# A change to a kernel

A Trainium2 kernel in Tile. Each change is traced through the code before it is run; then its result is given, and at the end why.

## The inputs

From the reference program:

~~~python
D_MODEL = 1024
BATCH = 1
SEQ = 1024
DEPTH = 2
N_EVEN = (DEPTH + 1) // 2
N_ODD = DEPTH // 2
RMS_EPS = 1e-6
A_WIDTH = D_MODEL
A_HEAD_DIM = 64
A_HEADS = A_WIDTH // A_HEAD_DIM
A_PATTERNS = ((128, 1), (512, 4), (2048, 16))
A_BLOCK = 128
B_WIDTH = D_MODEL
B_EXPAND = 128
B_HEADS = B_WIDTH // B_EXPAND
B_HEAD_DIM = B_WIDTH // B_HEADS
B_CHUNK = 64
EVEN_SIZES = (A_WIDTH, A_WIDTH, A_WIDTH, A_WIDTH, B_WIDTH, B_WIDTH, B_WIDTH, B_WIDTH)
EVEN_IN = sum(EVEN_SIZES)
EVEN_MIX = A_WIDTH + B_WIDTH
C_HEAD_K = 128
C_HEAD_V = 128
C_K_HEADS = D_MODEL // C_HEAD_K
C_V_HEADS = 2 * C_K_HEADS
C_KEY_WIDTH = C_K_HEADS * C_HEAD_K
C_VAL_WIDTH = C_V_HEADS * C_HEAD_V
C_CONV = 4
C_CHUNK = 64
C_CONV_CH = 2 * C_KEY_WIDTH + C_VAL_WIDTH
ODD_SIZES = (C_CONV_CH, C_VAL_WIDTH, C_V_HEADS, C_V_HEADS)
ODD_IN = sum(ODD_SIZES)
kernel_name = 'hybrid_dilated_hgrn2_gdn_trunk'
_drawn_inputs = setup_inputs
def setup_inputs(seed: int = 0) -> dict:
    key = jax.random.key(seed)
    ks = jax.random.split(key, 16)
    f32 = jnp.float32
    nrm = lambda k, shp, sc: jax.random.normal(k, shp, f32) * sc
    dt = jnp.exp(jax.random.uniform(ks[10], (N_ODD, C_V_HEADS), f32, math.log(1e-3), math.log(1e-1)))
    return {
        'x': nrm(ks[0], (BATCH, SEQ, D_MODEL), 1.0),
        'norm_w': 1.0 + nrm(ks[1], (DEPTH, D_MODEL), 0.02),
        'final_norm_w': 1.0 + nrm(ks[2], (D_MODEL,), 0.02),
        'even_w_in': nrm(ks[3], (N_EVEN, D_MODEL, EVEN_IN), D_MODEL ** -0.5),
        'even_w_out': nrm(ks[4], (N_EVEN, EVEN_MIX, D_MODEL), EVEN_MIX ** -0.5),
        'hgrn_lb_logits': nrm(ks[5], (N_EVEN, B_HEADS * B_EXPAND), 0.1),
        'hgrn_norm_w': 1.0 + nrm(ks[6], (N_EVEN, B_HEAD_DIM), 0.02),
        'odd_w_in': nrm(ks[7], (N_ODD, D_MODEL, ODD_IN), D_MODEL ** -0.5),
        'odd_conv_w': nrm(ks[8], (N_ODD, C_CONV, C_CONV_CH), C_CONV ** -0.5),
        'odd_dt_bias': jnp.log(jnp.expm1(dt)),
        'odd_a_log': jnp.log(jax.random.uniform(ks[9], (N_ODD, C_V_HEADS), f32, 1.0, 16.0)),
        'odd_norm_w': 1.0 + nrm(ks[11], (N_ODD, C_HEAD_V), 0.02),
        'odd_w_out': nrm(ks[12], (N_ODD, C_VAL_WIDTH, D_MODEL), C_VAL_WIDTH ** -0.5),
    }
def setup_inputs(seed=0):
    import zlib
    import numpy as np
    out = dict(_drawn_inputs(seed))
    spreads = {}
    factors = {'final_norm_w': 2.783, 'hgrn_norm_w': 5.788, 'odd_norm_w': 5.654}
    for name, (base, spread) in spreads.items():
        noise = np.random.default_rng([zlib.crc32(name.encode()), seed]).standard_normal(out[name].shape)
        drawn = base * np.exp(spread * noise) if base else spread * noise
        out[name] = jnp.asarray(drawn.astype(out[name].dtype))
    for name, factor in factors.items():
        out[name] = (out[name] * factor).astype(out[name].dtype)
    return out
~~~

## The kernel

This version passes the check below. Parts that the changes do not touch are left out, as marked.

~~~python
from contextlib import ExitStack
import numpy as np
import concourse.bass as bass
import concourse.tile as tile
from concourse import mybir
from concourse._compat import with_exitstack
F32 = mybir.dt.float32
F32R = mybir.dt.float32r
BF16 = mybir.dt.bfloat16
I32 = mybir.dt.int32
AF = mybir.ActivationFunctionType
ALU = mybir.AluOpType
PSUM = bass.MemoryType.PSUM
DRAM = bass.MemoryType.DRAM
P = 128
D = 1024
T = 1024
NT = T // P
KC = D // P
EPS = 1e-6
NW = 7
NFAR = 6
WG = 32 * NFAR + 256
C_ID = 0
C_G = C_ID + 128
C_TRI = C_G + WG
C_MS = C_TRI + 128
C_MA = C_MS + 128
C_LV = C_MA + 128
C_ID32 = C_LV + 5 * 16
C_T0 = C_ID32 + 32
C_ALL = C_T0 + 512
# ... lines 33 to 37 left out
    def count(dist):
        cnt = np.zeros(dist.shape, np.int64)
        for window, dil in ((128, 1), (512, 4), (2048, 16)):
            cnt += (dist >= 0) & (dist <= window) & (dist % dil == 0)
        return np.where(cnt > 0, 8.0 * np.log(np.maximum(cnt, 1)), -1e30)
    for n in range(NFAR):
        key = np.arange(32)[None, :] * 4 + a[:, None]
# ... lines 45 to 62 left out
def trunk_kernel(ctx: ExitStack, tc: tile.TileContext, x, ew, ewo, ow, owab, owo, nw, fnw, lbl, hnw,
# ... lines 64 to 66 left out
    cp = ctx.enter_context(tc.tile_pool(name="cp", bufs=1))
    wp = ctx.enter_context(tc.tile_pool(name="wp", bufs=3))
    hp = ctx.enter_context(tc.tile_pool(name="hp", bufs=1))
    dp = ctx.enter_context(tc.tile_pool(name="dp", bufs=1, space=DRAM))
    pp = ctx.enter_context(tc.tile_pool(name="pp", bufs=1, space=PSUM))
    BANKS = {"pj": 2, "a": 2, "b": 2, "c": 1, "d": 1}
    def bank(tag, shape, name):
        return pp.tile(shape, F32, name=name, tag=tag, bufs=BANKS[tag])
    ident = cp.tile([P, 128], F32, name="ident")
    epsc = cp.tile([P, 1], F32, name="epsc")
    dve.memset(epsc, EPS)
    def load_row(dst, row):
        nc.sync.dma_start(dst, bass.AP(tensor=row.tensor, offset=row.offset, ap=[[0, P], [1, row.shape[-1]]]))
# ... lines 80 to 84 left out
    def cut(src, hi, lo, name):
        raw = wp.tile([P, 512], F32, name=f"raw{name}", tag="raw", bufs=2)
        nc.sync.dma_start(raw, src)
        act.copy(hi, raw)
        dve.tensor_tensor(lo, raw, hi.bitcast(F32), op=ALU.subtract)
    def load_unit():
        i, (src, n) = next(queue, (0, (None, 0)))
        if src is owab:
            raw = wp.tile([P, KC * 32], F32, name="wab", tag="lo", bufs=NW)
# ... lines 94 to 96 left out
        for g in range(n):
            hi = wp.tile([P, 512], F32R, name=f"w{i}_hi{g}", tag="hi", bufs=NW)
            lo = wp.tile([P, 512], F32R, name=f"w{i}_lo{g}", tag="lo", bufs=NW)
# ... lines 100 to 102 left out
    ahead = []
    def unit(first=lambda: None):
        w = ahead.pop() if ahead else load_unit()
        first()
        ahead.append(load_unit())
        return w
    def by_k(w, n):
        m = 512 // n
        return [[z[:, k % m * n:k % m * n + n] for z in w[k // m]] for k in range(KC)]
    def mm3(ps, lh, ll, rh, rl, start, stop):
        pe.matmul(ps, lh, rh, start=start, stop=False)
        pe.matmul(ps, lh, rl, start=False, stop=False)
        pe.matmul(ps, ll, rh, start=False, stop=stop)
    def mix(main, fill, scale=1.0):
        debt = 0.0
        for need in main:
            debt += need * scale
            while debt > 0:
                did = next(fill, None)
                if did is None:
                    break
                debt -= did
    def blend(side, fill, scale=1.0):
        debt = 0.0
        for need, did in side:
            yield did
            debt += need * scale
            while debt > 0:
                did = next(fill, None)
                if did is None:
                    break
                debt -= did
                yield did
        yield from fill
    def drain(fill):
        for _ in fill:
            pass
    HN = {}
    def hn_tiles():
        for n in ("hi", "lo"):
            HN[n] = [hp.tile([P, 4, T], F32R, name=f"hn_{n}{i}", tag=f"{n}{i}") for i in range(2)]
    def hn(part, k, s):
        return HN[part][k // 4][:, k % 4, s]
    def rsqrt(y, x, tmp):
        dve.tensor_scalar(y.bitcast(I32), x.bitcast(I32), -0.5, 1597463007.0, op0=ALU.mult, op1=ALU.add)
        for _ in range(3):
            dve.scalar_tensor_tensor(tmp, x, -0.5, y, op0=ALU.mult, op1=ALU.mult)
            dve.tensor_tensor(tmp, tmp, y, op=ALU.mult)
            dve.scalar_tensor_tensor(y, tmp, 1.5, y, op0=ALU.add, op1=ALU.mult)
    def norm_stats(src, t, sm, scr, parts=1):
        ss = sm.tile([P, 2], F32, name=f"ss{t}", tag="ss", bufs=3)
# ... lines 154 to 159 left out
        sd = sm.tile([P, 1], F32, name=f"sd{t}", tag="sd", bufs=3)
        act.activation(sd, ss, AF.Sqrt, bias=epsc, scale=1.0 / D)
        rs = sm.tile([P, 1], F32, name=f"rs{t}", tag="rs", bufs=3)
        dve.reciprocal(rs, sd)
        return rs
    def norm_T(src, t, sm, nwb, xn):
        rs = norm_stats(src, t, sm, xn)
        dve.scalar_tensor_tensor(xn, src, rs, nwb, op0=ALU.mult, op1=ALU.mult)
        for h in range(2):
            ps = bank("a", [P, 4, 128], f"nt{t}_{h}")
            for c in range(4):
                pe.transpose(ps[:, c, :], xn[:, (4 * h + c) * 128:(4 * h + c + 1) * 128], ident)
            hi = HN["hi"][h][:, :, t * 128:(t + 1) * 128]
            act.copy(hi, ps)
            dve.tensor_tensor(HN["lo"][h][:, :, t * 128:(t + 1) * 128], ps, hi.bitcast(F32), op=ALU.subtract)
    def proj_cols(w, c, name, evac, halves=(0, 1), mid=None):
        w = by_k(w[2 * c:2 * c + 2], 128)
        for half in halves:
            ps = bank("pj", [P, 512], f"{name}_{half}")
            s = slice(half * 512, half * 512 + 512)
            for k, (hi, lo) in enumerate(w):
                mm3(ps, hi, lo, hn("hi", k, s), hn("lo", k, s), k == 0, k == KC - 1)
                if k == KC - 1:
                    if mid and half == 0:
                        mid()
                    evac(s, ps)
                if k % 2:
                    yield 1.3
    def proj_toks(w, name, evac, mid={}):
        w = by_k(w, 256)
        for t in range(NT):
            ps = bank("pj", [P, 256], f"{name}_{t}")
            s = slice(t * 128, t * 128 + 128)
            for k, (hi, lo) in enumerate(w):
                mm3(ps, hn("hi", k, s), hn("lo", k, s), hi, lo, k == 0, k == KC - 1)
                if k == KC - 1:
                    evac(t, ps)
                if k % 4 == 3:
                    yield 1.3
            if t in mid:
                mid[t]()
    def out_proj(groups, y_parts, hres, after, tags, lead=0.0):
        n_ = 0
        y = [y_parts(groups[0])]
        for g in groups:
            yh, yl = y.pop()
            w = unit(lambda: g < groups[-1] and y.append(y_parts(g + 1)))
            if lead and g == groups[0]:
                yield lead
            order = [(t, h) for t in range(NT) for h in range(2)]
            for t, half in order if g == 7 else sorted(order, key=lambda z: z[1]):
                s = slice(t * 128, t * 128 + 128)
                n = slice(half * 512, half * 512 + 512)
                ps = bank(tags[n_ % len(tags)], [P, 512], f"op{g}_{t}_{half}")
                n_ += 1
                for c in range(2):
                    mm3(ps, yh[c][:, s], yl[c][:, s], *w[2 * half + c], c == 0, c == 1)
                src, dst = hres(t, g)
                dve.tensor_tensor(dst[:, n], src[:, n], ps, op=ALU.add)
                if g == 7 and half:
                    after(t)
                yield 1.3
    def y_load(yh, yl, row):
        for c in range(2):
            for half in range(2):
                n = slice(half * 512, half * 512 + 512)
                cut(ymix[row + c * 128:row + c * 128 + 128, n], yh[c][:, n], yl[c][:, n], f"y{row}_{c}_{half}")
        return yh, yl
    def y_tile(tag, g):
        y = hp.tile([P, 2, 2, T], F32R, name=f"yp{tag}_{g}", tag=tag)
        return [y[:, 0, c, :] for c in range(2)], [y[:, 1, c, :] for c in range(2)]
    ymix = dp.tile([2 * D, T], F32, name="ymix")
    h1 = dp.tile([T, D], F32, name="h1")
    def even_layer(es):
        ep = es.enter_context(tc.tile_pool(name="ev", bufs=2))
        sm = es.enter_context(tc.tile_pool(name="evs", bufs=2))
        BIGS = {n: 2 for n in ("X0", "X1", "v", "sg", "y")}
        HGS = {"q": 2, "f": 2, "AT": 2, "tot": 2, "osb": 2, "kn": 1, "S": 1, "nwb": 1, "x": 2}
        WAY = {"nwb": 1, "yh": 2, "yl": 2, "xn": 2, "h4": 1, "h5": 1, "h6": 1, "h7": 1}
        pool_of = {}
        stage = ExitStack()
        def open_stage(name, tags=()):
            stage.close()
            p_ = stage.enter_context(tc.tile_pool(name=name, bufs=1))
            pool_of.clear()
            pool_of.update({t: (p_, n) for t, n in dict(tags).items()})
            pool_of.update({t: (ep, n) for t, n in BIGS.items()})
            return p_
        def big(tag, name, shape=(P, 1024), dt=F32):
            p_, n = pool_of[tag]
            return p_.tile(list(shape), dt, name=name, tag=tag, bufs=n)
        open_stage("hg", HGS)
        hn_tiles()
        xs = [big("osb", "x0")]
        warm = sm.tile([P, 2], F32, name="warm", bufs=1)
        act.activation(warm[:, 0:1], epsc, AF.Exp)
        nl = lbl.shape[0]
        lb, le, lm, ls, lb1 = (sm.tile([P, 8], F32, name=f"lb{i}", bufs=1) for i in range(5))
        lt = sm.tile([P, nl, 8], F32, name="lt", bufs=1)
# ... lines 259 to 285 left out
        masks = sm.tile([P, 5, 16], F32, name="lvm", bufs=1)
        nc.sync.dma_start(masks, cst[:, C_LV:C_LV + 80].rearrange("p (l c) -> p l c", l=5))
        id32 = sm.tile([P, 32], F32, name="id32", bufs=1)
        nc.sync.dma_start(id32, cst[:, C_ID32:C_ID32 + 32])
        hw = sm.tile([P, 1], F32, name="hw", bufs=1)
# ... lines 291 to 298 left out
            def ev_f(s, ps):
                act.activation(f[:, s], ps, AF.Sigmoid)
                act.activation(kt[:, s], ps, AF.Sigmoid, scale=-1.0)
# ... lines 302 to 311 left out
            def ev_v(t, ps):
                act.copy(v[:, t, :], ps[:, 0:128])
                act.activation(sg[:, t, :], ps[:, 128:256], AF.Sigmoid)
                dve.tensor_tensor(sg[:, t, :], ps[:, 128:256], sg[:, t, :], op=ALU.mult)
            yield from proj_toks(w, f"bi{b}", ev_v)
        INS = {}
        def hgrn_chain(b):
            q, qt, kt, f, v, sg = INS[b]
            AT = big("AT", f"AT{b}", (P, NT, 128))
            AD = sm.tile([P, NT, 32], F32, name=f"AD{b}", tag="ql")
# ... lines 322 to 386 left out
            S = big("S", f"bS{b}", (P, NT, 128))
# ... lines 388 to 399 left out
            ss = sm.tile([P, NT], F32, name=f"bss{b}", tag="bss")
            for h in range(2):
                ops = bank("b", [P, 4, 128], f"bops{b}_{h}")
                for c in range(4 * h, 4 * h + 4):
                    s = slice(c * 128, (c + 1) * 128)
                    pe.matmul(ops[:, c - 4 * h, :], AT[:, c, :], v[:, c, :], start=True, stop=c == 0)
                    if c:
                        pe.matmul(ops[:, c - 4 * h, :], qt[:, s], S[:, c - 1, :], start=False, stop=True)
                dve.tensor_copy(osb[:, 4 * h:4 * h + 4, :], ops)
                for c in range(4 * h, 4 * h + 4):
                    jk = sm.tile([P, 128], BF16, name=f"bj{b}_{c}", tag="bj")
                    act.activation(jk, ops[:, c - 4 * h, :], AF.Square, accum_out=ss[:, c:c + 1])
                yield 1.0
            sd = sm.tile([P, NT], F32, name=f"bsd{b}", tag="bsd")
            act.activation(sd, ss, AF.Sqrt, bias=epsc, scale=1.0 / 128)
            rs = sm.tile([P, NT], F32, name=f"brs{b}", tag="brs")
            dve.reciprocal(rs, sd)
            pool.tensor_tensor(sg, sg, rs[:, :, None].to_broadcast([P, NT, 128]), op=ALU.mult)
            pool.tensor_tensor(osb, osb, sg, op=ALU.mult)
            yield 7.0
            y = big("y", f"by{b}")
            for h in range(2):
                tp = bank("d", [P, 512], f"bt{b}_{h}")
                for c in range(4):
                    pe.transpose(tp[:, c * 128:(c + 1) * 128], osb[:, 4 * h + c, :], ident)
                act.activation(y[:, h * 512:h * 512 + 512], tp, AF.Copy, scale=hw)
            nc.sync.dma_start(ymix[D + b * 128:D + (b + 1) * 128, :], y)
        def attn_in(p):
            w = unit()
            q, k = big("X0", f"aq{p}"), big("X1", f"ak{p}")
            yield from proj_cols(w, 0, f"aq{p}", lambda s, ps: act.copy(q[:, s], ps))
            yield from proj_cols(w, 1, f"ak{p}", lambda s, ps: dve.tensor_copy(k[:, s], ps))
            w = unit()
            v = big("v", f"v{p}", (P, NT, 128))
            sg = big("sg", f"sg{p}", (P, NT, 128))
            INS[p] = [q, k, v, sg]
            def ev_v(t, ps):
                dve.tensor_copy(v[:, t, :], ps[:, 0:128])
                th = sm.tile([P, 128], F32, name=f"th{p}_{t}", tag="th")
                act.activation(th, ps[:, 128:256], AF.Tanh, scale=0.5)
                dve.scalar_tensor_tensor(sg[:, t, :], th, 1.0, ps[:, 128:256], op0=ALU.add, op1=ALU.mult)
            yield from proj_toks(w, f"av{p}", ev_v)
        def blocks(p):
            v = INS[p][2]
            V4 = at.tile([P, 4, NT, 128], F32, name=f"V4_{p}", tag="V4")
            for a in range(4):
                for b in range(4):
                    nc.sync.dma_start(V4[32 * a:32 * a + 32, b], v[32 * b:32 * b + 32])
            VF = at.tile([P, NFAR, 128], F32, name=f"VF{p}", tag="VF")
            vr = v.rearrange("(c a) t d -> a c t d", a=4)
            for a in range(4):
                nc.sync.dma_start(VF[32 * a:32 * a + 32], vr[a, :, 0:NFAR, :])
            return V4, VF
        def scores(p, i, den):
            q, k = INS[p][:2]
            qv = q.rearrange("p (t c a) -> p t a c", c=32, a=4)
            kv = k.rearrange("p (t c a) -> p t a c", c=32, a=4)
            far = max(i - 1, 0)
            w0 = WG - (256 + 32 * far if i else 128)
            n0 = 32 * NFAR if i else 32 * NFAR + 128
            S = [bank("a", [P, 512], f"S{p}_{i}_{e}") for e in range(2)]
            for a in range(4):
                r = slice(32 * a, 32 * a + 32)
                for e in range(2):
                    d = slice(64 * e, 64 * e + 64)
                    pe.matmul(S[e][r, n0:WG], qv[d, i, a, :], k[d, max(i - 1, 0) * 128:(i + 1) * 128], start=True, stop=True)
            for a in range(4):
                r = slice(32 * a, 32 * a + 32)
                for e in range(2 if far else 0):
                    d = slice(64 * e, 64 * e + 64)
                    pe.matmul(S[e][r, w0:n0], qv[d, i, a, :], kv[d, 0:far, a, :], start=True, stop=True)
            Pm = at.tile([P, 2, WG], F32, name=f"P{p}_{i}", tag="Pm", bufs=2)
            mx = sm.tile([P, 2], F32, name=f"mx{p}_{i}", tag="mx", bufs=3)
            for e in range(2):
                dve.tensor_tensor_reduce(Pm[:, e, w0:], S[e][:, w0:WG], G[:, w0:], 1.0, -3e38, op0=ALU.add, op1=ALU.max,
                                         accum_out=mx[:, e:e + 1])
            nmx = sm.tile([P, 2], F32, name=f"nm{p}_{i}", tag="nmx", bufs=3)
            dve.tensor_scalar(nmx, mx, -0.125, None, op0=ALU.mult)
            for e in range(2):
                act.activation(Pm[:, e, w0:], Pm[:, e, w0:], AF.Exp, bias=nmx[:, e:e + 1], scale=0.125,
                               accum_out=den[:, i, e:e + 1])
            return Pm, w0
        def turn(i, Pm, w0):
            dve.transpose(PB[:, :, i * WG + w0:(i + 1) * WG], Pm[:, :, w0:])
        def near(vb, o, j):
            n = 2 if j < NT - 1 else 1
            for b in range(4):
                s = j * WG + 32 * (NFAR + 4 + b)
                for a in range(4):
                    r = slice(32 * a, 32 * a + 32)
                    for e in range(2):
                        d = slice(64 * e, 64 * e + 64)
                        x = PB[r, e, s:s + 32]
                        if n == 2:
                            x = PB[r, e, s:s + 2 * (WG - 128)].rearrange("p (n x) -> p n x", n=2)[:, :, 0:32]
                        pe.matmul(o[a][d, 32 * j:32 * j + 32 * n], vb[0][r, b, j, d], x, start=j == 0 and b == 0,
                                  stop=False, skip_group_check=True)
        def distant(vb, o):
            for j in range(NFAR):
                s, n = (j + 2) * WG + 32 * (NFAR - 1), NFAR - j
                for a in range(4):
                    r = slice(32 * a, 32 * a + 32)
                    for e in range(2):
                        d = slice(64 * e, 64 * e + 64)
                        x = PB[r, e, s:s + n * (WG - 32)].rearrange("p (n x) -> p n x", n=n)[:, :, 0:32]
                        pe.matmul(o[a][d, 32 * (j + 2):256], vb[1][r, j, d], x, start=False, stop=j == NFAR - 1,
                                  skip_group_check=True)
        def weigh(p):
            sg, den = INS[p][3], DEN[p]
            rd = sm.tile([P, NT, 2], F32, name=f"rd{p}", tag="rd")
            rv = rd.rearrange("(c a) t e -> a c t e", a=4)
            for a in range(4):
                nc.sync.dma_start(rv[a], den[32 * a:32 * a + 32])
            dve.reciprocal(rd, rd)
            g = sg.rearrange("p t (e d) -> p t e d", e=2)
            pool.tensor_tensor(g, g, rd[:, :, :, None].to_broadcast([P, NT, 2, 64]), op=ALU.mult)
        def write(p):
            sg, o = INS[p][3], O[p]
            y = big("y", f"ay{p}")
            for h in range(2):
                tp = bank("a", [P, 512], f"gt{p}_{h}")
                for t in range(4):
                    pe.transpose(tp[:, t * 128:(t + 1) * 128], sg[:, 4 * h + t, :], ident)
                act.mul(y[:, h * 512:h * 512 + 512], tp, 0.5)
            yv = y.rearrange("p (t c a) -> p a t c", c=32, a=4)
            for a in range(4):
                dve.tensor_tensor(yv[:, a], o[a].rearrange("p (t c) -> p t c", c=32), yv[:, a], op=ALU.mult)
            nc.sync.dma_start(ymix[p * 128:(p + 1) * 128, :], y)
        def attn(p):
            DEN[p] = den = sm.tile([P, NT, 2], F32, name=f"den{p}", tag="den")
            for i in range(NT):
                if i == 2:
                    O[p] = [bank(t, [P, 256], f"o{p}_{n}") for n, t in enumerate("bbcd")]
                Pm, w0 = scores(p, i, den[:])
                if i > 1:
                    near(VB[p], O[p], i - 2)
                if i == 0 and p:
                    weigh(p - 1)
                yield 2.6
                if i == 0 and p:
                    rest(p - 1)
                if i == 1 and p:
                    write(p - 1)
                turn(i, Pm, w0)
                if i == 0:
                    VB[p] = blocks(p)
                yield 2.6
        def rest(p):
            near(VB[p], O[p], NT - 2)
            near(VB[p], O[p], NT - 1)
            distant(VB[p], O[p])
        DEN, O, VB = {}, {}, {}
        h, h2, ready = [], [], [0]
        def out_first(groups, tags, lead=0.0):
            if not h:
                lo = hp.tile([P, 4, D], F32, name="hres", tag="lo1")
                h.extend([big(n, f"hres{t}") for t, n in enumerate(("X0", "X1", "v", "sg"))] + [lo[:, t, :] for t in range(4)])
            yield from out_proj(groups, y_parts, hres, after, tags, lead)
        def hres(t, g):
            if g == 0:
                for n in range(ready[0], min(t + 3, NT)):
                    nc.sync.dma_start(h[n], x[n * 128:(n + 1) * 128, :])
                ready[0] = max(ready[0], min(t + 3, NT))
            if g >= 4 and not h2:
                h2.extend(h[:4] + [big(f"h{t}", f"hresb{t}") for t in range(4, 8)])
            return (h2 if g > 4 else h)[t], (h2 if g >= 4 else h)[t]
        def y_parts(g):
            if g < 7:
                r = y_load(*y_tile(("hi0", "hi1", "lo0")[g % 3], g), (g * 256 + D) % (2 * D))
                return r
            yh = [big("yh", f"yh{c}", dt=F32R) for c in range(2)]
            yl = [big("yl", f"yl{c}", dt=F32R) for c in range(2)]
            return y_load(yh, yl, D - 256)
        def after(t):
            if t == 0:
                hn_tiles()
                nwb1.append(big("nwb", "nwb1"))
                load_row(nwb1[0], nw[1])
            nc.sync.dma_start(h1[t * 128:(t + 1) * 128, :], h2[t])
            norm_T(h2[t], t, sm, nwb1[0], big("xn", f"xn1_{t}"))
        nwb1 = []
        drain(hgrn_in(0))
        for b in range(8):
            fill = hgrn_in(b + 1) if b < 7 else attn_in(0)
            mix(hgrn_chain(b), fill, 1.2)
            drain(fill)
        at = open_stage("at")
        G = at.tile([P, WG], F32, name="G")
        nc.sync.dma_start(G, cst[:, C_G:C_G + WG])
        PB = at.tile([P, 2, NT * WG + 192], F32, name="PB")
        with tc.manual_schedule(engines={mybir.EngineType.PE}):
            for p in range(8):
                fill = attn_in(p + 1) if p < 7 else out_first(range(4), ["pj"], 6.0)
                mix(attn(p), fill, 1.0)
                if p < 7:
                    drain(fill)
            weigh(7)
            rest(7)
            mix(iter([5.2]), fill)
            write(7)
            drain(fill)
        open_stage("wy", WAY)
        drain(out_first(range(4, 8), ["pj", "b"]))
# ... lines 603 to 605 left out
    gcd = dp.tile([P, 128], F32, name="gcd")
    def odd_layer(es):
        sp = es.enter_context(tc.tile_pool(name="od", bufs=1))
        gt = {n: sp.tile([P, NT, 16], F32, name=f"g_{n}") for n in ("beta", "gc", "ngc", "eg", "nbeg", "etl", "egl")}
        MS = sp.tile([P, 128], F32, name="MS")
        nc.sync.dma_start(MS, cst[:, C_MS:C_MS + 128])
        MA = sp.tile([P, 128], F32, name="MA")
        nc.sync.dma_start(MA, cst[:, C_MA:C_MA + 128])
        cws = sp.tile([P, 32, 4], F32, name="cws")
        nc.sync.dma_start(cws, cw)
        ow_ = sp.tile([P, 1], F32, name="onws")
        nc.sync.dma_start(ow_, onw)
        dve.tensor_scalar(ow_, ow_, 0.5, None, op0=ALU.mult)
        def gates():
            cs = sp.tile([P, 4, 128], F32, name="gcs_", tag="T64")
# ... lines 621 to 629 left out
            ab = sp.tile([P, T], F32, name="ab", tag="LpQ")
# ... lines 631 to 646 left out
            tmp = sp.tile([P, 6, NT, 16], F32, name="gtmp", tag="L", bufs=2)
# ... lines 648 to 676 left out
        KT, KN, SC, Q, BV, CQ, SS, VT, US = {}, {}, {}, {}, {}, {}, {}, {}, {}
        def conv(w, c, tile_no, name, dst, mid=None):
            ub = sp.tile([P, T + 3], F32, name=f"u{name}", tag="ub")
            dve.memset(ub[:, 0:3], 0.0)
            a = []
            def ev(s, ps):
                act.copy(ub[:, 3 + s.start:3 + s.stop], ps)
                if not a:
                    a.append(dst())
                act.activation(a[0][:, s], ub[:, 3 + s.start:3 + s.stop], AF.Copy, scale=cws[:, tile_no, 3:4])
                for i in range(3):
                    dve.scalar_tensor_tensor(a[0][:, s], ub[:, i + s.start:i + s.stop], cws[:, tile_no, i:i + 1], a[0][:, s],
                                             op0=ALU.mult, op1=ALU.add)
                act.activation(ub[:, s], a[0][:, s], AF.Tanh, scale=0.5)
                dve.scalar_tensor_tensor(a[0][:, s], ub[:, s], 1.0, a[0][:, s], op0=ALU.add, op1=ALU.mult)
            yield from proj_cols(w, c, f"p{name}", ev, mid=mid)
        def turn_qk(src, ss, name):
            tps = []
            for h in range(2):
                tp = bank("a", [P, 4, 128], f"{name}_{h}")
                for c in range(4):
                    pe.transpose(tp[:, c, :], src[:, (4 * h + c) * 128:(4 * h + c + 1) * 128], ident)
                for c in range(4):
                    jk = sp.tile([P, 128], BF16, name=f"j{name}_{h}_{c}", tag="jkq", bufs=2)
                    act.activation(jk, tp[:, c, :], AF.Square, accum_out=ss[:, 4 * h + c:4 * h + c + 1])
                tps.append(tp)
            return tps
        def k_tile(j):
            KT[j] = sp.tile([P, T], F32, name=f"kT{j}", tag="kT", bufs=3)
            return KT[j]
        def q_tile(j):
            Q[j] = sp.tile([P, T], F32, name=f"q{j}", tag="q", bufs=2)
            return Q[j]
        def turn_q(j):
            CQ[j] = sp.tile([P, NT], F32, name=f"cq{j}", tag="cq", bufs=3)
            ss = sp.tile([P, NT], F32, name=f"qss{j}", tag="qss", bufs=2)
            turn_qk(Q[j], ss, f"tq{j}")
            dve.tensor_scalar(CQ[j], ss, 4.0 * EPS, 128.0 * EPS, op0=ALU.add, op1=ALU.mult)
        def turn_k(j):
            ss = sp.tile([P, NT], F32, name=f"kss{j}", tag="kss", bufs=2)
            tps = turn_qk(KT[j], ss, f"tk{j}")
            rn = sp.tile([P, NT], F32, name=f"rn{j}", tag="rn", bufs=2)
            tm = sp.tile([P, NT], F32, name=f"rt{j}", tag="rt", bufs=2)
# ... lines 720 to 722 left out
            sc = SC[j] = sp.tile([P, 3, NT, 2], F32, name=f"sc{j}", tag="sc", bufs=3)
# ... lines 724 to 726 left out
            kn = KN[j] = sp.tile([P, NT, 128], F32, name=f"kn{j}", tag="kn", bufs=3)
            for h in range(2):
                (dve.tensor_copy if h else act.copy)(kn[:, 4 * h:4 * h + 4, :], tps[h])
        def v_tile(j, e):
            VT[e] = sp.tile([P, T], F32, name=f"vT{j}_{e}", tag="cv")
            return VT[e]
        def turn_v(j, e):
            if e == 0:
                BV[j] = sp.tile([P, NT, 2, 128], F32, name=f"bv{j}", tag="bv", bufs=2)
            for h in range(2):
                tp = bank("a", [P, 4, 128], f"tv{j}_{e}_{h}")
                for c in range(4):
                    pe.transpose(tp[:, c, :], VT[e][:, (4 * h + c) * 128:(4 * h + c + 1) * 128], ident)
                b_ = SC[j][:, 2, 4 * h:4 * h + 4, e:e + 1]
                dve.tensor_tensor(BV[j][:, 4 * h:4 * h + 4, e, :], tp, b_.to_broadcast([P, 4, 128]), op=ALU.mult)
        def proj(j):
            w = unit()
            yield from conv(w, 0, j, f"q{j}", lambda: q_tile(j), lambda: None if j else turn_k(0))
            if j < 7:
                yield from conv(w, 1, 9 + j, f"k{j + 1}", lambda: k_tile(j + 1), lambda: turn_q(j))
            w = unit()
            yield from conv(w, 0, 16 + 2 * j, f"v{j}_0", lambda: v_tile(j, 0), lambda: turn_k(j + 1) if j < 7 else turn_q(j))
            yield from conv(w, 1, 17 + 2 * j, f"v{j}_1", lambda: v_tile(j, 1), lambda: turn_v(j, 0))
            if j:
                yield from gate(j - 1, {1: lambda: turn_v(j, 1)})
            else:
                turn_v(0, 1)
        DONE, Z = [0] * 8, [{} for _ in range(8)]
        def gated(hh, t):
            if t in Z[hh] and t < DONE[hh]:
                pool.tensor_tensor(BV[hh][:, t], BV[hh][:, t], Z[hh].pop(t), op=ALU.mult)
        def gate(hh, mid):
            z7 = sp.tile([P, NT, 2, 128], F32, name="z7", tag="L", bufs=2) if hh == 7 else None
            def ev(t, ps):
                sz = z7[:, t] if hh == 7 else sp.tile([P, 2, 128], F32, name=f"sz{hh}_{t}", tag="sz", bufs=3)
                ps = ps.rearrange("p (e d) -> p e d", e=2)
                act.activation(sz, ps, AF.Tanh, scale=0.5)
                dve.scalar_tensor_tensor(sz, sz, 1.0, ps, op0=ALU.add, op1=ALU.mult)
                Z[hh][t] = sz
                gated(hh, t)
# ... lines 767 to 770 left out
        def way_out(hh):
            bv, ss, cq = BV[hh], SS[hh], CQ[hh]
            dve.scalar_tensor_tensor(ss, ss, 1.0 / 128, cq[:, :, None].to_broadcast([P, NT, 2]), op0=ALU.mult, op1=ALU.add)
            rs = sp.tile([P, NT, 2], F32, name=f"ors{hh}", tag="ors", bufs=2)
            tm = sp.tile([P, NT, 2], F32, name=f"ort{hh}", tag="ort")
# ... lines 776 to 780 left out
            for e in range(2):
                for h in range(2):
                    y = sp.tile([P, 512], F32, name=f"oy{hh}_{e}_{h}", tag="T64" if h else "oy")
# ... lines 784 to 789 left out
        def decays(hh, c, w):
            g = sp.tile([P, 2, 128], F32, name=f"gc{w}{hh}_{c}", tag=f"gc{w}", bufs=2)
            nc.sync.dma_start(g, bass.AP(tensor=gcd.tensor, offset=gcd.offset + (c * 16 + 2 * hh) * 128,
                                         ap=[[0, P], [128, 2], [1, 128]]))
            return g
        def invert(hh):
            kT = KT[hh]
            L = sp.tile([P, 16, 128], F32, name=f"L{hh}", tag="L", bufs=2)
            Lg = sp.tile([P, 16, 32], F32, name=f"Lg{hh}", tag="Lg")
            def decay_l(c):
                gcB = decays(hh, c, "l")
                dve.tensor_tensor(gcB, gcB, MS[:, None, :].to_broadcast([P, 2, 128]), op=ALU.add)
                for e in range(2):
                    act.activation(gcB[:, e, :], gcB[:, e, :], AF.Exp, scale=-1.0,
                                   bias=gt["gc"][:, c, 2 * hh + e:2 * hh + e + 1])
                return gcB
# ... lines 806 to 822 left out
            Lp = sp.tile([P, 32, 32], F32, name=f"Lp{hh}", tag="LpQ")
            dve.transpose(Lp, Lg.rearrange("p u j -> p j u")[:, :, None, :].to_broadcast([P, 32, 2, 16]))
            Tp = sp.tile([P, 32, 16], F32, name=f"Tp{hh}", tag="Tp")
            nc.sync.dma_start(Tp, cst[:, C_T0:C_T0 + 512].rearrange("p (i j) -> p i j", i=32))
            for k in range(31):
                n = k // 2 + 1
                tm = sp.tile([P, 31, 16], F32, name=f"tm{hh}_{k}", tag="tm")
# ... lines 830 to 832 left out
            Tn = sp.tile([P, 16, 32], F32, name=f"Tn{hh}", tag="tm")
            dve.transpose(Tn.rearrange("p u (j h) -> p j h u", h=2), Tp.rearrange("p i j -> p j i"))
            Un = sp.tile([P, 16, 32], F32, name=f"Un{hh}", tag="Lg")
            dve.transpose(Un, Tn)
            U = L
            T64 = sp.tile([64, 16, 64], F32, name=f"T64_{hh}", tag="T64")
# ... lines 839 to 846 left out
            Q_ = sp.tile([P, 16, 64], F32, name=f"Q{hh}", tag="LpQ")
# ... lines 848 to 889 left out
        def recur(hh):
            kT, kn, q, bv, U = KT[hh], KN[hh], Q[hh], BV[hh], US[hh]
            ss = SS[hh] = sp.tile([P, NT, 2], F32, name=f"oss{hh}", tag="oss", bufs=2)
            def decay_a(c):
                DA = decays(hh, c, "a")
                dve.tensor_tensor(DA, DA, MA[:, None, :].to_broadcast([P, 2, 128]), op=ALU.add)
                for e in range(2):
                    act.activation(DA[:, e, :], DA[:, e, :], AF.Exp, bias=gt["ngc"][:, c, 2 * hh + e:2 * hh + e + 1])
                return DA
            def attend(c):
                DA = ahead_a.pop()
                if c < NT - 1:
                    ahead_a.append(decay_a(c + 1))
                qk = bank("d", [P, 128], f"qk{hh}_{c}")
                s = slice(c * 128, (c + 1) * 128)
                pe.matmul(qk, kT[:, s], q[:, s], start=True, stop=True)
                A = sp.tile([P, 2, 128], F32, name=f"A{hh}_{c}", tag="A", bufs=2)
                dve.tensor_tensor(A, qk[:, None, :].to_broadcast([P, 2, 128]), DA, op=ALU.mult)
                return A
            ahead_a = [decay_a(0)]
            A = attend(0)
            St = None
            for c in range(NT):
                col = [slice(2 * hh + e, 2 * hh + e + 1) for e in range(2)]
                s = slice(c * 128, (c + 1) * 128)
                if c:
                    ks = bank("b", [P, 2, 128], f"ks{hh}_{c}")
                    pe.matmul(ks, kT[:, s], St, start=True, stop=True)
                    r_ = sp.tile([P, 2, 128], F32, name=f"r{hh}_{c}", tag="r")
# ... lines 919 to 923 left out
                    oq = sp.tile([P, 2, 128], F32, name=f"oq{hh}_{c}", tag="oq")
# ... lines 925 to 932 left out
                if c < NT - 1:
                    vt = sp.tile([P, 2, 128], F32, name=f"vt{hh}_{c}", tag="vt")
                    dve.tensor_tensor(vt, vp, gt["etl"][:, c, 2 * hh:2 * hh + 2, None].to_broadcast([P, 2, 128]), op=ALU.mult)
                vn = sp.tile([P, 2, 128], F32, name=f"vn{hh}_{c}", tag="vn")
                act.copy(vn, vp)
                yield 1.0
                if c < NT - 1:
                    kv = bank("b", [P, 2, 128], f"kv{hh}_{c}")
                    pe.matmul(kv, kn[:, c, :], vt, start=True, stop=True)
                    Sn = sp.tile([P, 2, 128], F32, name=f"S{hh}_{c}", tag="S", bufs=2)
# ... lines 943 to 952 left out
                A = attend(c + 1) if c < NT - 1 else None
# ... lines 954 to 957 left out
                for e in range(2):
                    jk = sp.tile([P, 128], BF16, name=f"oj{hh}_{c}_{e}", tag="jk", bufs=2)
# ... lines 960 to 964 left out
        def hres(t, g=None):
            r = hr[t // 4][:, t % 4, :]
            return (r, r) if g is not None else r
        def y_parts(g):
            if g:
                return y_load(*y_tile(f"lo{g % 2}", 8 + g), g * 256)
            yh = [sp.tile([P, T], F32R, name=f"oyh{c}", tag="kT", bufs=3) for c in range(2)]
            yl = [sp.tile([P, T], F32R, name=f"oyl{c}", tag="kn", bufs=3) for c in range(2)]
            y_load(yh, yl, 0)
            for t in range(NT):
                nc.sync.dma_start(hres(t), h1[t * 128:(t + 1) * 128, :])
            return yh, yl
        def after(t):
            o = sp.tile([P, D], F32, name=f"fo{t}", tag="kn", bufs=3)
            rs = norm_stats(hres(t), f"f{t}", sp, o, 2 if t == NT - 1 else 1)
            m = D // 2 if t == NT - 1 else D
            for n in range(0, D, m):
                dve.scalar_tensor_tensor(o[:, n:n + m], hres(t)[:, n:n + m], rs, nwf[:, n:n + m], op0=ALU.mult, op1=ALU.mult)
                nc.sync.dma_start(out[t * 128:(t + 1) * 128, n:n + m], o[:, n:n + m])
        def out_last(groups, tags):
            if not hr:
                hr.extend(hp.tile([P, 4, D], F32, name=f"hr{i}", tag=f"hi{i}") for i in range(2))
            yield from out_proj(groups, y_parts, hres, after, tags)
        def seq(*gs):
            for g in gs:
                yield from g
        def start():
            yield from conv(unit(), 1, 8, "k0", lambda: k_tile(0))
            yield from proj(0)
        fill = blend(gates(), start())
        while 0 not in KN:
            next(fill)
        drain(blend(invert(0), fill, 0.8))
        for hh in range(8):
            fill = proj(hh + 1) if hh < 7 else seq(gate(7, {}), out_last(range(3), ["pj"]))
            if hh < 7:
                fill = blend(invert(hh + 1), fill, 0.8)
            if hh:
                fill = blend(way_out(hh - 1), fill, 0.8)
            mix(recur(hh), fill, 2.8)
            drain(fill)
        nwf = sp.tile([P, D], F32, name="nwf", tag="ub")
        load_row(nwf, fnw)
# ... lines 1008 to 1010 left out
def host_layout(a):
    ew = a["even_w_in"][0]
    r128 = [np.arange(p * 128, p * 128 + 128) for p in range(8)]
    cols = []
    for s in r128:
        cols += [[s, 1024 + s], [np.r_[2048 + s, 3072 + s]]]
    for s in r128:
        cols += [[4096 + s, 5120 + s], [np.r_[6144 + s, 7168 + s]]]
    def unit(w, c):
        return np.concatenate([w[:, i].reshape(KC, P, len(i)).transpose(1, 0, 2).reshape(P, -1) for i in c], 1)
    def rows(w):
        return w.reshape(8, 2, P, 2, 512).transpose(0, 2, 3, 1, 4).reshape(8, P, 2 * D)
    ow = a["odd_w_in"][0]
    ocols = []
    for h, s in enumerate(r128):
        s2 = np.r_[h * 256:h * 256 + 256]
        ocols += [[s, 1024 + (s + 128) % 1024], [2048 + s2[:128], 2048 + s2[128:]], [4096 + s2]]
    ewo = a["even_w_out"][0]
    r = {
        "x": a["x"].reshape(T, D),
        "ew": np.stack([unit(ew, c) for c in cols]),
        "ewo": rows(np.concatenate([ewo[D:], ewo[:D]])),
        "ow": np.stack([unit(ow, c) for c in ocols]),
        "owab": unit(ow, [np.r_[6144:6176]]),
        "owo": rows(a["odd_w_out"][0]),
        "nw": a["norm_w"],
# ... lines 1037 to 1046 left out
_INS = ["x", "ew", "ewo", "ow", "owab", "owo", "nw", "fnw", "lbl", "hnw", "cw", "dtb", "alog", "onw", "cst"]
def kernel(**inputs):
# ... lines 1049 to 1053 left out
    for name in _INS:
        a = host[name]
        arrays[f"in_{name}_dram"] = a
        args.append(nc.dram_tensor(f"in_{name}_dram", a.shape, mybir.dt.from_np(a.dtype), kind="ExternalInput").ap())
    args.append(nc.dram_tensor("out_0_dram", (T, D), F32, kind="ExternalOutput").ap())
# ... lines 1059 to 1063 left out
~~~

## The check

Each version is built for the chip and then run in the instruction-level simulator with its race detector on. The run must end, and the outputs must be finite and agree with the reference within bounds. A version can fail by a data race, a semaphore race, a deadlock, NaN or inf, wrong values, a read of memory that it has not written, or a refusal by the build. The simulator fills memory that was never written with NaN and refuses most reads of bytes that still belong to an earlier tile. Tile gives a tile its slot at its first write; tiles of one tag take their slots in the order in which the code first writes them, while other ready work may be reordered; a deadlock over slots is found when the kernel is built. The race detector takes semaphore waits and drains, with what follows from them, as order. Queue order serves between TensorE's matmuls and transposes, except in the row-tile case below; on another engine it does not order a compute instruction's write after an earlier compute instruction's read, whatever the distance. It also counts as data races, when nothing orders them, two engines on one PSUM bank and 32-partition quadrant, reads included; two matmuls from different row tiles of one tiling mode into one bank and quadrant; and two Pool instructions in which different Q7 cores both read or both write the same 16 partitions, the cores being counted from each operand's start partition. A wait on an engine's compute instruction covers its earlier compute instructions. Most reads of SBUF or PSUM bytes last written under another tensor's name are refused, padding included.

## Change 1, to the kernel above

~~~diff
--- before.py
+++ after.py
@@ -207,7 +207,11 @@
             if lead and g == groups[0]:
                 yield lead
             order = [(t, h) for t in range(NT) for h in range(2)]
-            for t, half in order if g == 7 else sorted(order, key=lambda z: z[1]):
+            if lead and g == groups[0]:
+                order = order[8:] + order[:8]
+            elif g < 7:
+                order.sort(key=lambda z: z[1])
+            for t, half in order:
                 s = slice(t * 128, t * 128 + 128)
                 n = slice(half * 512, half * 512 + 512)
                 ps = bank(tags[n_ % len(tags)], [P, 512], f"op{g}_{t}_{half}")
@@ -233,7 +237,7 @@
     def even_layer(es):
         ep = es.enter_context(tc.tile_pool(name="ev", bufs=2))
         sm = es.enter_context(tc.tile_pool(name="evs", bufs=2))
-        BIGS = {n: 2 for n in ("X0", "X1", "v", "sg", "y")}
+        BIGS = {"X0": 2, "X1": 2, "v": 2, "sg": 3, "y": 2}
         HGS = {"q": 2, "f": 2, "AT": 2, "tot": 2, "osb": 2, "kn": 1, "S": 1, "nwb": 1, "x": 2}
         WAY = {"nwb": 1, "yh": 2, "yl": 2, "xn": 2, "h4": 1, "h5": 1, "h6": 1, "h7": 1}
         pool_of = {}
@@ -426,32 +430,35 @@
             nc.sync.dma_start(ymix[D + b * 128:D + (b + 1) * 128, :], y)
         def attn_in(p):
             w = unit()
-            q, k = big("X0", f"aq{p}"), big("X1", f"ak{p}")
-            yield from proj_cols(w, 0, f"aq{p}", lambda s, ps: act.copy(q[:, s], ps))
-            yield from proj_cols(w, 1, f"ak{p}", lambda s, ps: dve.tensor_copy(k[:, s], ps))
-            w = unit()
             v = big("v", f"v{p}", (P, NT, 128))
             sg = big("sg", f"sg{p}", (P, NT, 128))
-            INS[p] = [q, k, v, sg]
+            INS[p] = [v, sg]
             def ev_v(t, ps):
                 dve.tensor_copy(v[:, t, :], ps[:, 0:128])
                 th = sm.tile([P, 128], F32, name=f"th{p}_{t}", tag="th")
                 act.activation(th, ps[:, 128:256], AF.Tanh, scale=0.5)
                 dve.scalar_tensor_tensor(sg[:, t, :], th, 1.0, ps[:, 128:256], op0=ALU.add, op1=ALU.mult)
             yield from proj_toks(w, f"av{p}", ev_v)
-        def blocks(p):
-            v = INS[p][2]
-            V4 = at.tile([P, 4, NT, 128], F32, name=f"V4_{p}", tag="V4")
-            for a in range(4):
-                for b in range(4):
-                    nc.sync.dma_start(V4[32 * a:32 * a + 32, b], v[32 * b:32 * b + 32])
-            VF = at.tile([P, NFAR, 128], F32, name=f"VF{p}", tag="VF")
-            vr = v.rearrange("(c a) t d -> a c t d", a=4)
-            for a in range(4):
-                nc.sync.dma_start(VF[32 * a:32 * a + 32], vr[a, :, 0:NFAR, :])
-            return V4, VF
+            w = unit()
+            q, k = big("X0", f"aq{p}"), big("X1", f"ak{p}")
+            INS[p] += [q, k]
+            yield from proj_cols(w, 0, f"aq{p}", lambda s, ps: act.copy(q[:, s], ps))
+            yield from proj_cols(w, 1, f"ak{p}", lambda s, ps: dve.tensor_copy(k[:, s], ps))
+        def blocks(p, h):
+            v = INS[p][0]
+            V4 = at.tile([P, 4, NT // 2, 128], F32, name=f"V4{h}_{p}", tag=f"V4{h}")
+            for b in range(4):
+                for a in range(4):
+                    nc.sync.dma_start(V4[32 * a:32 * a + 32, b], v[32 * b:32 * b + 32, NT // 2 * h:NT // 2 * h + NT // 2, :])
+            VB.setdefault(p, []).append(V4)
+            if h:
+                VF = at.tile([P, NFAR, 128], F32, name=f"VF{p}", tag="VF")
+                vr = v.rearrange("(c a) t d -> a c t d", a=4)
+                for a in range(4):
+                    nc.sync.dma_start(VF[32 * a:32 * a + 32], vr[a, :, 0:NFAR, :])
+                VB[p].append(VF)
         def scores(p, i, den):
-            q, k = INS[p][:2]
+            q, k = INS[p][2:]
             qv = q.rearrange("p (t c a) -> p t a c", c=32, a=4)
             kv = k.rearrange("p (t c a) -> p t a c", c=32, a=4)
             far = max(i - 1, 0)
@@ -492,20 +499,20 @@
                         x = PB[r, e, s:s + 32]
                         if n == 2:
                             x = PB[r, e, s:s + 2 * (WG - 128)].rearrange("p (n x) -> p n x", n=2)[:, :, 0:32]
-                        pe.matmul(o[a][d, 32 * j:32 * j + 32 * n], vb[0][r, b, j, d], x, start=j == 0 and b == 0,
+                        pe.matmul(o[a][d, 32 * j:32 * j + 32 * n], vb[j // 4][r, b, j % 4, d], x, start=j == 0 and b == 0,
                                   stop=False, skip_group_check=True)
-        def distant(vb, o):
-            for j in range(NFAR):
+        def distant(vb, o, js):
+            for j in js:
                 s, n = (j + 2) * WG + 32 * (NFAR - 1), NFAR - j
                 for a in range(4):
                     r = slice(32 * a, 32 * a + 32)
                     for e in range(2):
                         d = slice(64 * e, 64 * e + 64)
                         x = PB[r, e, s:s + n * (WG - 32)].rearrange("p (n x) -> p n x", n=n)[:, :, 0:32]
-                        pe.matmul(o[a][d, 32 * (j + 2):256], vb[1][r, j, d], x, start=False, stop=j == NFAR - 1,
+                        pe.matmul(o[a][d, 32 * (j + 2):256], vb[2][r, j, d], x, start=False, stop=j == NFAR - 1,
                                   skip_group_check=True)
         def weigh(p):
-            sg, den = INS[p][3], DEN[p]
+            sg, den = INS[p][1], DEN[p]
             rd = sm.tile([P, NT, 2], F32, name=f"rd{p}", tag="rd")
             rv = rd.rearrange("(c a) t e -> a c t e", a=4)
             for a in range(4):
@@ -514,7 +521,7 @@
             g = sg.rearrange("p t (e d) -> p t e d", e=2)
             pool.tensor_tensor(g, g, rd[:, :, :, None].to_broadcast([P, NT, 2, 64]), op=ALU.mult)
         def write(p):
-            sg, o = INS[p][3], O[p]
+            sg, o = INS[p][1], O[p]
             y = big("y", f"ay{p}")
             for h in range(2):
                 tp = bank("a", [P, 512], f"gt{p}_{h}")
@@ -527,45 +534,52 @@
             nc.sync.dma_start(ymix[p * 128:(p + 1) * 128, :], y)
         def attn(p):
             DEN[p] = den = sm.tile([P, NT, 2], F32, name=f"den{p}", tag="den")
+            if not p:
+                blocks(0, 0)
             for i in range(NT):
                 if i == 2:
                     O[p] = [bank(t, [P, 256], f"o{p}_{n}") for n, t in enumerate("bbcd")]
                 Pm, w0 = scores(p, i, den[:])
                 if i > 1:
                     near(VB[p], O[p], i - 2)
+                elif p:
+                    rest(p - 1, i)
                 if i == 0 and p:
                     weigh(p - 1)
+                if i == 1:
+                    blocks(p, 1)
                 yield 2.6
-                if i == 0 and p:
-                    rest(p - 1)
                 if i == 1 and p:
                     write(p - 1)
                 turn(i, Pm, w0)
-                if i == 0:
-                    VB[p] = blocks(p)
+                if i == 5 and p < 7:
+                    blocks(p + 1, 0)
                 yield 2.6
-        def rest(p):
-            near(VB[p], O[p], NT - 2)
-            near(VB[p], O[p], NT - 1)
-            distant(VB[p], O[p])
+        def rest(p, n):
+            near(VB[p], O[p], NT - 2 + n)
+            distant(VB[p], O[p], (range(2), range(2, NFAR))[n])
         DEN, O, VB = {}, {}, {}
-        h, h2, ready = [], [], [0]
+        h, h2, ready, asked = [], [], [4, 5, 6, 7, 0, 1, 2, 3], set()
         def out_first(groups, tags, lead=0.0):
             if not h:
                 lo = hp.tile([P, 4, D], F32, name="hres", tag="lo1")
                 h.extend([big(n, f"hres{t}") for t, n in enumerate(("X0", "X1", "v", "sg"))] + [lo[:, t, :] for t in range(4)])
             yield from out_proj(groups, y_parts, hres, after, tags, lead)
+        def load_h(n):
+            for t in [ready.pop(0) for _ in range(min(n, len(ready)))]:
+                nc.sync.dma_start(h[t], x[t * 128:(t + 1) * 128, :])
         def hres(t, g):
-            if g == 0:
-                for n in range(ready[0], min(t + 3, NT)):
-                    nc.sync.dma_start(h[n], x[n * 128:(n + 1) * 128, :])
-                ready[0] = max(ready[0], min(t + 3, NT))
+            if g == 0 and t not in asked:
+                asked.add(t)
+                load_h(1)
             if g >= 4 and not h2:
                 h2.extend(h[:4] + [big(f"h{t}", f"hresb{t}") for t in range(4, 8)])
             return (h2 if g > 4 else h)[t], (h2 if g >= 4 else h)[t]
         def y_parts(g):
             if g < 7:
                 r = y_load(*y_tile(("hi0", "hi1", "lo0")[g % 3], g), (g * 256 + D) % (2 * D))
+                if g == 0:
+                    load_h(2)
                 return r
             yh = [big("yh", f"yh{c}", dt=F32R) for c in range(2)]
             yl = [big("yl", f"yl{c}", dt=F32R) for c in range(2)]
@@ -594,8 +608,11 @@
                 if p < 7:
                     drain(fill)
             weigh(7)
-            rest(7)
-            mix(iter([5.2]), fill)
+            mix(iter([2.6]), fill)
+            rest(7, 0)
+            mix(iter([2.6]), fill)
+            rest(7, 1)
+            mix(iter([2.6]), fill)
             write(7)
             drain(fill)
         open_stage("wy", WAY)
@@ -1013,7 +1030,7 @@
     r128 = [np.arange(p * 128, p * 128 + 128) for p in range(8)]
     cols = []
     for s in r128:
-        cols += [[s, 1024 + s], [np.r_[2048 + s, 3072 + s]]]
+        cols += [[np.r_[2048 + s, 3072 + s]], [s, 1024 + s]]
     for s in r128:
         cols += [[4096 + s, 5120 + s], [np.r_[6144 + s, 7168 + s]]]
     def unit(w, c):
~~~

### Trace

1. Hunks in order.
 - `out_proj`: for `lead and g == groups[0]` the order becomes `order[8:] + order[:8]`; otherwise it is sorted for g < 7 and natural for g = 7.
 - `BIGS`: tag `sg` goes from 2 to 3 slots.
 - `attn_in`: the v/gate unit comes before the q/k unit; `INS[p]` becomes `[v, sg, q, k]`.
 - `blocks(p, h)`: tag `V4` becomes `V40` and `V41`, each [P,4,4,128]; `VF` is filled when h = 1.
 - `scores`, `near`, `distant`, `weigh`, `write`: indices follow.
 - `attn`, `rest`: `rest` is split in two; `blocks` moves to i = 1 and i = 5.
 - `hres`, `load_h`, `y_parts`: the x loads come in order 4..7, 0..3.
 - The tail: three mixes of 2.6 around the two `rest` halves.
 - `host_layout`: the two attention units per p are swapped.

2. Weights. `cols` now gives `[np.r_[2048 + s, 3072 + s]]` first, then `[s, 1024 + s]`. Each is 2048 columns wide (8·256, or 2·8·128), so `np.stack` still holds. `attn_in` takes its first `unit()` for `proj_toks` (`by_k(w, 256)`, two k per group) and its second for `proj_cols` (`w[2c:2c+2]`). The roles match the swap, provided the queue takes the units of a pair in array order, as the old code also consumed them. The queue's own lines are left out.

3. Weight slots: can the prefetch close a cycle? Two units need 8 `hi` tiles and NW is 7, so the last group of the prefetched unit waits for group 0 of the current one. In `proj_toks` group 0 is last read at t = 7; in `proj_cols` after c = 0. Neither reading needs the waiting group, and the fixed PE stream places both before the next unit's matmuls. The held `raw` slot leaves another, and `y_parts(0)` comes after all of `attn_in(7)`. No cycle.

4. `INS` uses. `attn(p)` runs after `drain` of `attn_in(p)`, so `INS[p][2:]` holds q and k. `weigh` and `write` take index 1, `sg`; `blocks` takes index 0, `v`. During `hgrn_chain(7)` the fill overwrites only `INS[0]`, while the chain unpacked `INS[7]`. Correct.

5. Is v(p+1) fully written, in code order, before `blocks(p + 1, 0)` at i = 5? By then `attn(p)` has yielded twice for i = 0..4 and once for i = 5: 11 · 2.6 = 28.6. The fill yields 1.3, so 22 steps have been taken. `proj_toks` has 8 · 2 = 16 yields and the last `evac(7, ps)` comes before the sixteenth. All eight `dve.tensor_copy(v[:, t, :], ...)` are traced first, so the DMAs depend on the ones that they read, t = 0..3. For p = 0, `blocks(0, 0)` follows the drained `attn_in(0)`, and `at` is already bound.

6. `V40`, one slot. Its readers are `near(j)` with j//4 = 0, j = 0..3; j = 3 is issued at i = 5, before `blocks(p + 1, 0)`. After that only `vb[1]` is read until the next p. `V41`: readers are j = 4..7; j = 6 comes in `rest(p-1, 0)` at i = 0, j = 7 in `rest(p-1, 1)` at i = 1, and `blocks(p, 1)` follows in that same i = 1. `VF`: `distant` over 0..1, then 2..5, also before `blocks(p, 1)`. First reads of `V41(p)` are at i = 6. The list is `[V40, V41, VF]` for each p, so `vb[2]` is `VF`.

7. Shapes. `V4[32a:32a+32, b]` is [32,4,128]; the source `v[32b:32b+32, 4h:4h+4, :]` is the same. `vb[j // 4][r, b, j % 4, d]` for j = 6 picks token block 4 + 2. All 16 DMAs fill 4 a × 4 b, so no byte of a half is unwritten. Partitions move only through dim 0, as the Trainium skill's SBUF page requires.

8. Slots of v and sg. At the start of `attn(p)`'s fill, v(p+1) takes v(p-1)'s slot; v(p-1) was last read by `blocks(p-1, 1)` in `attn(p-1)`. sg(p+1) is written while sg(p-1) awaits `write`: three live tiles, three slots. sg(p-2) was finished by `write(p-2)` in the preceding pass. That is what the new slot serves.

9. `PB`: does `turn` overwrite data that `rest` still needs? `rest(p-1, 0)` runs before `turn(0)`. `rest(p-1, 1)` runs after `turn(0)` and before `turn(1)`; it reads `near(7)` in block 7 and `distant` j = 2..5 from (j+2)·448 + 160, so blocks 4..7. `turn(0)` writes only 320..447 of block 0. `distant` for j = 0 reads blocks 2..7 from 2·448 + 160, and w0 at i = 2 is 448 - 288 = 160, written. Closed.

10. Accumulation. Start is set only at j = 0, b = 0, clearing the bits of each bank and of the quadrants of d. The rest accumulate, or overwrite where the bit is clear, as the Trainium skill's PSUM page states. The new sequence near 6, distant 0–1, near 7, distant 2–5 sums the same terms, and stop still falls at j = 5. Between the halves the PE writes S in `a` and projections in `pj`, not `b`, `c`, `d`. Row tile a writes only `o[a]`, so two row tiles do not meet in a bank. `write(p-1)` follows `rest(p-1, 1)`, and `O[p]` is first written at i = 2. No collision.

11. Loading h. `ready` is [4,5,6,7,0,1,2,3]. `y_parts(0)` loads 4 and 5. Then t = 4 loads 6, t = 5 loads 7, t = 6 loads 0, t = 7 loads 1, t = 0 loads 2, t = 1 loads 3, t = 2 and 3 load none. Every tile is loaded before its add. `out_first` fills `h` before `out_proj` starts, so `load_h(2)` has it. The order covers t = 4..7 with both halves, then 0..3: all 16 pairs. Tag `lo1` is free once `attn_in(7)` has finished; `hres0..3` reuse slots of earlier pairs. In the odd layer lead is 0, so its order is as before.

12. Tail. `weigh(7)`, `rest(7, 0)`, `rest(7, 1)`, then `write(7)`; `VB[7]` has three entries. `y_parts(7)` reads rows 768.. after `write(7)`. The fill touches `pj` only.

13. Space. `V4` stays 16 KiB in all, so growth is one `sg` tile, 4 KiB. In the `at` stage the visible tiles are: `hp` 64, `wp` 32, `ev` 44, G 1.75, PB 29.5, V4 16, VF 3, Pm 7, in all 197.25 KiB, plus ident, epsc and `sm`. In `hg`, with every tag at 4 KiB, 64 + 32 + 44 + 60 = 200 KiB, plus ident and about 5 KiB of visible `sm`, against roughly 208. Some `hg` tile shapes lie in left-out lines, so the total cannot be closed; nothing printed exceeds the limit.

14. Weighing. No fault of order, index or slot was found. The riskiest new access is the early `V40` refill reading v(p+1) at i = 5; the 16 fill steps before the 22 consumed, and `near(3)` issued just above, close it. What remains is the unseen part of the space total. Forecast: the version passes.

Verdict before the run: it passes the check (chance of passing: 82 in 100).

### Result

The version passed the check. It also gave the right result on a Trainium2 chip.

## Why change 1 passed

A near version deadlocked:

~~~text
DeadlockException: Deadlock detected!
Tile hres_13321 (needed by I-13343, InstDMACopy from kernel.py::570) is waiting for a slot of tag 'lo1' of pool 'hp' (bufs=1); all of that tag's slots are held by hn_lo1_86.
Tile w21_hi3_7573 (needed by I-7577, InstTensorCopy from kernel.py::88) is waiting for a slot of tag 'hi' of pool 'wp' (bufs=7); all of that tag's slots are held by w20_hi0_7156, w20_hi1_7162, w20_hi2_7168, w20_hi3_7174, w21_hi0_7555, w21_hi1_7561, w21_hi2_7567.
Tile raww22_1_8125 (needed by I-8126, InstDMACopy from kernel.py::87) is waiting for a slot of tag 'raw' of pool 'wp' (bufs=2); all of that tag's slots are held by raww21_3_7575, raww22_0_8119.
[cut]
~~~

From that version to this one:

~~~diff
--- before.py
+++ after.py
@@ -238,5 +238,5 @@
         ep = es.enter_context(tc.tile_pool(name="ev", bufs=2))
         sm = es.enter_context(tc.tile_pool(name="evs", bufs=2))
-        BIGS = {n: 2 for n in ("X0", "X1", "v", "sg", "y")}
+        BIGS = {"X0": 2, "X1": 2, "v": 2, "sg": 3, "y": 2}
         HGS = {"q": 2, "f": 2, "AT": 2, "tot": 2, "osb": 2, "kn": 1, "S": 1, "nwb": 1, "x": 2}
         WAY = {"nwb": 1, "yh": 2, "yl": 2, "xn": 2, "h4": 1, "h5": 1, "h6": 1, "h7": 1}
~~~

The risky spot is the slot of `sg`. `attn_in(p + 1)` now produces the gate first, so the first write of sg(p+1) comes early in `attn(p)`, while sg(p) is live and sg(p-1) still awaits the transposes of `write(p - 1)`. Three tiles are live, and `"sg": 3` holds them.

With two slots, the `scalar_tensor_tensor` of t = 0 must wait for `write(p - 1)`. That call comes after three yields of 2.6, and each takes two fill steps of 1.3. Six steps of `proj_toks` therefore precede it: t = 0, 1 and 2. Tag `pj` has two banks, so t = 2 needs the bank of t = 0, which its `ev_v` cannot release. The PE stream is fixed by `tc.manual_schedule`, so the transposes of `write(p - 1)` stay behind the blocked matmul, and the cycle closes.

The message fits. The four `w20_hi` groups are still held, likely by the gate unit of pair 2, so `w21_hi3_7573` waits. `hres_13321` waits for `hn_lo1_86`, which the stuck projections still read. The printed part names no `sg` tile, so the pair is likely rather than shown, but `BIGS` is the only difference. The deciding rule comes from the code and from the stated slot rule: a tile takes its slot at its first write.

The trace in hindsight. Step 8 decided it: "three live tiles, three slots", with sg(p-2) already finished, is the reason the version builds. It did not go on to say what two slots would do: a blocked `pj` bank ahead of `write(p - 1)` in the fixed PE order. Step 14 ranked the early `V40` refill as the riskiest access, while the near run shows that the `sg` slot was the place that breaks. Step 2 rested on the left-out queue and step 13 on an open space total. The build and the right values settle both for this version, and the chip run was right as well.

To carry over. When a producer is moved earlier in an interleaved loop with a fixed PE order, count the live tiles of its tag at the new first write, and check whether the PE work that frees the oldest slot is queued behind matmuls that need the producer's banks back.
